# Head-paired mLSTM recurrence stage with four accumulator banks per step, and a new order of the SBUF pools

A Trainium2 kernel in Tile, reviewed for correctness before it was run.

## The reference

~~~python
import math
import jax, jax.numpy as jnp
from jax import lax
import numpy as np
D_MODEL = 1024
BATCH = 1
SEQ = 256
DEPTH = 2
EPS = 1e-6
A_HEADS = 8
A_DHEAD = 64
A_QK = A_HEADS * 2 * A_DHEAD
A_V = A_HEADS * 2 * A_DHEAD
Q_BLOCK = 128
M_HEADS = 8
M_DQK = 64
M_DV = 128
M_QK = M_HEADS * M_DQK
M_V = M_HEADS * M_DV
CONV_K = 4
CHUNK = 64
F_BIAS_OFFSET = 3.0
D_FF = 2816
FFN_SCALE = 0.5
SPLIT_SIZES = [A_QK, A_QK, A_V, M_QK, M_QK, M_V, M_V, M_HEADS, M_HEADS, 2 * D_MODEL]
SPLIT_IDX = [int(v) for v in np.cumsum(SPLIT_SIZES)[:-1]]
C_IN = int(sum(SPLIT_SIZES))
kernel_name = "hybrid_diffattn_mlstm_macaron"
def rmsnorm(x, w):
    xf = x.astype(jnp.float32)
    y = xf * lax.rsqrt(jnp.mean(xf * xf, axis=-1, keepdims=True) + EPS)
    return (y * w.astype(jnp.float32)).astype(x.dtype)
def swiglu(h, w_gu, w_down):
    g, u = jnp.split(h @ w_gu, 2, axis=-1)
    return (jax.nn.silu(g) * u) @ w_down
def causal_depthwise_conv(x, w, b):
    c = x.shape[-1]
    y = lax.conv_general_dilated(x, w[:, None, :].astype(x.dtype), window_strides=(1,),
                                 padding=[(CONV_K - 1, 0)],
                                 dimension_numbers=('NWC', 'WIO', 'NWC'),
                                 feature_group_count=c)
    return y + b
def diff_attention(q, k, v, lam, lam_init, norm_w):
    b_, s_, _ = q.shape
    nb = s_ // Q_BLOCK
    scale = A_DHEAD ** -0.5
    qb = q.reshape(b_, nb, Q_BLOCK, A_HEADS, 2, A_DHEAD).transpose(1, 0, 3, 4, 2, 5)
    kh = k.reshape(b_, s_, A_HEADS, 2, A_DHEAD).transpose(0, 2, 3, 1, 4)
    vh = v.reshape(b_, s_, A_HEADS, 2 * A_DHEAD).transpose(0, 2, 1, 3)
    k_pos = jnp.arange(s_)
    lam32 = lam.astype(jnp.float32)
    def block(args):
        qblk, idx = args
        sc = jnp.einsum('bhmqd,bhmkd->bhmqk', qblk, kh).astype(jnp.float32) * scale
        q_pos = idx * Q_BLOCK + jnp.arange(Q_BLOCK)
        causal = k_pos[None, :] <= q_pos[:, None]
        sc = jnp.where(causal, sc, -jnp.inf)
        p = jax.nn.softmax(sc, axis=-1)
        a = p[:, :, 0] - lam32 * p[:, :, 1]
        return jnp.einsum('bhqk,bhkv->bhqv', a.astype(vh.dtype), vh)
    o = lax.map(block, (qb, jnp.arange(nb)))
    o = o.transpose(1, 0, 3, 2, 4).reshape(b_, s_, A_HEADS, 2 * A_DHEAD)
    o = rmsnorm(o, norm_w) * (1.0 - lam_init)
    return o.reshape(b_, s_, A_V)
def mlstm_chunkwise(q, k, v, ig, fg):
    b_, s_ = q.shape[:2]
    nc = s_ // CHUNK
    f32 = jnp.float32
    def chunk(t, d):
        return t.astype(f32).reshape(b_, nc, CHUNK, M_HEADS, d).transpose(0, 3, 1, 2, 4)
    qc = chunk(q, M_DQK) * (M_DQK ** -0.5)
    kc = chunk(k, M_DQK)
    vc = chunk(v, M_DV)
    igc = ig.astype(f32).reshape(b_, nc, CHUNK, M_HEADS).transpose(0, 3, 1, 2)
    logf = jax.nn.log_sigmoid(fg.astype(f32)).reshape(b_, nc, CHUNK, M_HEADS).transpose(0, 3, 1, 2)
    bcum = jnp.cumsum(logf, axis=-1)
    b_last = bcum[..., -1]
    a = b_last[..., None] - bcum + igc
    m_loc = jnp.max(a, axis=-1)
    w = jnp.exp(a - m_loc[..., None])
    c_loc = jnp.einsum('bhcl,bhcld,bhclv->bhcdv', w, kc, vc)
    n_loc = jnp.einsum('bhcl,bhcld->bhcd', w, kc)
    def step(carry, xs):
        c_st, n_st, m_st = carry
        bl, ml, cl, nl = xs
        m_new = jnp.maximum(bl + m_st, ml)
        sp = jnp.exp(bl + m_st - m_new)
        sl = jnp.exp(ml - m_new)
        c_new = sp[..., None, None] * c_st + sl[..., None, None] * cl
        n_new = sp[..., None] * n_st + sl[..., None] * nl
        return (c_new, n_new, m_new), (c_st, n_st, m_st)
    init = (jnp.zeros((b_, M_HEADS, M_DQK, M_DV), f32),
            jnp.zeros((b_, M_HEADS, M_DQK), f32),
            jnp.zeros((b_, M_HEADS), f32))
    xs = (jnp.moveaxis(b_last, 2, 0), jnp.moveaxis(m_loc, 2, 0),
          jnp.moveaxis(c_loc, 2, 0), jnp.moveaxis(n_loc, 2, 0))
    _, (c_prev, n_prev, m_prev) = lax.scan(step, init, xs)
    c_prev = jnp.moveaxis(c_prev, 0, 2)
    n_prev = jnp.moveaxis(n_prev, 0, 2)
    m_prev = jnp.moveaxis(m_prev, 0, 2)
    tril = jnp.tril(jnp.ones((CHUNK, CHUNK), dtype=bool))
    dmat = bcum[..., :, None] - bcum[..., None, :] + igc[..., None, :]
    dmat = jnp.where(tril, dmat, -jnp.inf)
    m_inter = bcum + m_prev[..., None]
    m_t = jnp.maximum(m_inter, jnp.max(dmat, axis=-1))
    sc_inter = jnp.exp(m_inter - m_t)
    p = jnp.exp(dmat - m_t[..., None]) * jnp.einsum('bhcld,bhcsd->bhcls', qc, kc)
    num = sc_inter[..., None] * jnp.einsum('bhcld,bhcdv->bhclv', qc, c_prev) + \
        jnp.einsum('bhcls,bhcsv->bhclv', p, vc)
    den = sc_inter * jnp.einsum('bhcld,bhcd->bhcl', qc, n_prev) + jnp.sum(p, axis=-1)
    h = num / jnp.maximum(jnp.abs(den), jnp.exp(-m_t))[..., None]
    h = h.transpose(0, 2, 3, 1, 4).reshape(b_, s_, M_HEADS, M_DV)
    return h.astype(q.dtype)
def setup_inputs(seed: int = 0) -> dict:
    key = jax.random.key(seed)
    ks = iter(jax.random.split(key, 32))
    L = DEPTH
    def nrm(shape, scale):
        return scale * jax.random.normal(next(ks), shape, jnp.float32)
    def gain(shape):
        return 1.0 + nrm(shape, 0.05)
    return {
        "x": nrm((BATCH, SEQ, D_MODEL), 1.0),
        "ffn1_norm_pre": gain((L, D_MODEL)),
        "ffn1_w_gu": nrm((L, D_MODEL, 2 * D_FF), D_MODEL ** -0.5),
        "ffn1_w_down": nrm((L, D_FF, D_MODEL), D_FF ** -0.5),
        "ffn1_norm_post": gain((L, D_MODEL)),
        "mix_norm_pre": gain((L, D_MODEL)),
        "w_in": nrm((L, D_MODEL, C_IN), D_MODEL ** -0.5),
        "attn_lam_q1": nrm((L, A_DHEAD), 0.1),
        "attn_lam_k1": nrm((L, A_DHEAD), 0.1),
        "attn_lam_q2": nrm((L, A_DHEAD), 0.1),
        "attn_lam_k2": nrm((L, A_DHEAD), 0.1),
        "attn_norm_w": gain((L, 2 * A_DHEAD)),
        "conv_w": nrm((L, CONV_K, 2 * M_QK), CONV_K ** -0.5),
        "conv_b": nrm((L, 2 * M_QK), 0.02),
        "igate_b": nrm((L, M_HEADS), 0.1),
        "fgate_b": F_BIAS_OFFSET + nrm((L, M_HEADS), 0.5),
        "mlstm_norm_w": gain((L, M_HEADS, M_DV)),
        "w_proj_a": nrm((L, A_V, D_MODEL), A_V ** -0.5),
        "w_proj_m": nrm((L, M_V, D_MODEL), M_V ** -0.5),
        "gate_b": nrm((L, 2 * D_MODEL), 0.01),
        "w_out": nrm((L, D_MODEL, D_MODEL), D_MODEL ** -0.5),
        "mix_norm_post": gain((L, D_MODEL)),
        "ffn2_norm_pre": gain((L, D_MODEL)),
        "ffn2_w_gu": nrm((L, D_MODEL, 2 * D_FF), D_MODEL ** -0.5),
        "ffn2_w_down": nrm((L, D_FF, D_MODEL), D_FF ** -0.5),
        "ffn2_norm_post": gain((L, D_MODEL)),
    }
def reference(x, ffn1_norm_pre, ffn1_w_gu, ffn1_w_down, ffn1_norm_post, mix_norm_pre, w_in,
              attn_lam_q1, attn_lam_k1, attn_lam_q2, attn_lam_k2, attn_norm_w, conv_w, conv_b,
              igate_b, fgate_b, mlstm_norm_w, w_proj_a, w_proj_m, gate_b, w_out, mix_norm_post,
              ffn2_norm_pre, ffn2_w_gu, ffn2_w_down, ffn2_norm_post):
    b_, s_, _ = x.shape
    for l in range(DEPTH):
        h = rmsnorm(x, ffn1_norm_pre[l])
        x = x + FFN_SCALE * rmsnorm(swiglu(h, ffn1_w_gu[l], ffn1_w_down[l]), ffn1_norm_post[l])
        h = rmsnorm(x, mix_norm_pre[l])
        z = h @ w_in[l]
        aq, ak, av, mq, mk, mv, mo, mi, mf, gl = jnp.split(z, SPLIT_IDX, axis=-1)
        lam_init = 0.8 - 0.6 * math.exp(-0.3 * l)
        lam = (jnp.exp(jnp.sum(attn_lam_q1[l] * attn_lam_k1[l]))
               - jnp.exp(jnp.sum(attn_lam_q2[l] * attn_lam_k2[l])) + lam_init)
        ya = diff_attention(aq, ak, av, lam, lam_init, attn_norm_w[l])
        mqk = jax.nn.silu(causal_depthwise_conv(jnp.concatenate([mq, mk], axis=-1), conv_w[l], conv_b[l]))
        mq_c, mk_c = jnp.split(mqk, 2, axis=-1)
        hm = mlstm_chunkwise(mq_c.reshape(b_, s_, M_HEADS, M_DQK),
                             mk_c.reshape(b_, s_, M_HEADS, M_DQK),
                             mv.reshape(b_, s_, M_HEADS, M_DV),
                             mi + igate_b[l], mf + fgate_b[l])
        ym = (jax.nn.sigmoid(mo) * rmsnorm(hm, mlstm_norm_w[l]).reshape(b_, s_, M_V))
        g_a, g_m = jnp.split(jax.nn.sigmoid(gl + gate_b[l]), 2, axis=-1)
        merged = g_a * (ya @ w_proj_a[l]) + g_m * (ym @ w_proj_m[l])
        x = x + rmsnorm(merged @ w_out[l], mix_norm_post[l])
        h = rmsnorm(x, ffn2_norm_pre[l])
        x = x + FFN_SCALE * rmsnorm(swiglu(h, ffn2_w_gu[l], ffn2_w_down[l]), ffn2_norm_post[l])
    return x
_drawn_inputs = setup_inputs
def setup_inputs(seed=0):
    import zlib
    import numpy as np
    out = dict(_drawn_inputs(seed))
    spreads = {}
    factors = {'attn_lam_q2': 3.45, 'conv_b': 3.218, 'igate_b': 64.0, 'gate_b': 8.0}
    for name, (base, spread) in spreads.items():
        noise = np.random.default_rng([zlib.crc32(name.encode()), seed]).standard_normal(out[name].shape)
        drawn = base * np.exp(spread * noise) if base else spread * noise
        out[name] = __import__('jax').numpy.asarray(drawn.astype(out[name].dtype))
    for name, factor in factors.items():
        out[name] = (out[name] * factor).astype(out[name].dtype)
    return out
~~~

## The kernel before

This version passed the check below.

Parts that the change does not touch are left out, as marked.

~~~python
import heapq
import math
from contextlib import ExitStack
import concourse.bass as bass
import concourse.tile as tile
from concourse import mybir
from concourse.masks import make_identity
from concourse._compat import with_exitstack
F32 = mybir.dt.float32
F32R = mybir.dt.float32r
BF16 = mybir.dt.bfloat16
AF = mybir.ActivationFunctionType
ALU = mybir.AluOpType
AX = mybir.AxisListType
P = 128
D = 1024
KD = D // P
T = 2
FF = 2816
FC = 256
NCH = FF // FC
H = 8
EPS = 1e-6
NEG = -1e30
RAW_BUFS = 5
W_BUFS = 8
MM_NS = 216
TR_NS = 107
WARM0 = 5
WARM1 = 2
AHEAD = 4
PACE = 3600
HOLD = 4700
WAIT_FIRST = 3000
WAIT_RMS = 1600
WAIT_XT = 1700
WAIT_XT1 = 2700
WAIT_XT2 = 0
WAIT_MT = 2500
WAIT_HIDDEN = 3200
WAIT_TURN = 5500
# ... lines 42 to 45 left out
WAIT_PROB = 4500
WAIT_PROBT = 2500
WAIT_YA = 4000
WAIT_CONV = 1500
WAIT_NUM = 3200
WAIT_YM = 3800
# ... lines 52 to 54 left out
ATT_STEP1 = 7200
REC_AT0 = 4000
REC_AT1 = 0
REC_STEP0 = 5200
REC_STEP1 = 6000
COLS = 49
class WeightStream:
    def __init__(self, nc, raw, hi, lo):
        self.nc, self.raw_pool, self.hi, self.lo = nc, raw, hi, lo
        self.specs, self.index, self.left, self.raws, self.done = [], {}, [], {}, {}
        self.loaded = self.split = self.retired = 0
        self.last = 0
    def add(self, key, src, dims):
        self.index[key] = len(self.specs)
        self.specs.append((src, dims))
        self.left.append(T * math.prod(dims))
    def _view(self, tile, dims):
# ... lines 72 to 74 left out
    def load_to(self, n):
        while self.loaded < min(n, len(self.specs)):
            i = self.loaded
            src, dims = self.specs[i]
            self.raws[i] = self.raw_pool.tile([P, D], F32, tag="raw", name=f"raw{i}")
            dst = self._view(self.raws[i], dims)
            for s, part in src:
                self.nc.sync.dma_start(out=dst[(slice(None),) + part], in_=s)
            self.loaded += 1
    def split_parts(self, parts):
# ... lines 85 to 88 left out
        self.load_to(i + 1)
        raw = self.raws.pop(i)
        hi = self.hi.tile([P, D], F32R, tag="whi", name=f"whi{i}")
        lo = self.lo.tile([P, D], F32R, tag="wlo", name=f"wlo{i}")
        for at in range(0, m, m // parts):
            c = slice(at, at + m // parts)
            nc.scalar.copy(hi[:, c], raw[:, c])
            yield
            nc.vector.tensor_tensor(lo[:, c], raw[:, c], hi[:, c].bitcast(F32), op=ALU.subtract)
            yield
        self.done[i] = (self._view(hi, dims), self._view(lo, dims))
        self.split += 1
        self.load_to(self.split + RAW_BUFS)
    def split_to(self, n):
        while self.split < min(n, len(self.specs)):
            for _ in self.split_parts(1):
                pass
    def tick(self, now):
        while self.retired < len(self.left) and self.left[self.retired] <= 0:
            self.retired += 1
        if now >= self.last + PACE and self.split < self.retired + W_BUFS:
            self.split_to(self.split + 1)
            self.last = now
# ... lines 112 to 116 left out
class Flow:
    def __init__(self, weights):
        self.now, self.heap, self.count, self.weights = 0, [], 0, weights
    def spawn(self, gen, wait=0):
        task = [False]
        self._push(wait, gen, task)
# ... lines 123 to 126 left out
    def step(self):
# ... lines 128 to 130 left out
            cost, wait = next(gen)
        except StopIteration:
            task[0] = True
            return
        self.now += cost
        self._push(wait, gen, task)
    def ran(self, n):
        self.now += MM_NS * n
        while self.heap and self.heap[0][0] <= self.now:
            self.step()
        self.weights.tick(self.now)
    def need(self, *tasks):
        while not all(t[0] for t in tasks):
            self.step()
@with_exitstack
def kernel_body(ctx: ExitStack, tc: tile.TileContext, I, out):
    nc = tc.nc
    x_in = I["x"]
    L = I["w_in"].shape[0]
    ctx.enter_context(tc.manual_schedule(engines={mybir.EngineType.PE}))
    const = ctx.enter_context(tc.tile_pool(name="const", bufs=1))
    w4 = ctx.enter_context(tc.tile_pool(name="w4", bufs=4))
    wb = ctx.enter_context(tc.tile_pool(name="wb", bufs=2))
    w2 = ctx.enter_context(tc.tile_pool(name="w2", bufs=4))
    w1 = ctx.enter_context(tc.tile_pool(name="w1", bufs=6))
    sm = ctx.enter_context(tc.tile_pool(name="sm", bufs=3))
    xtp = ctx.enter_context(tc.tile_pool(name="xtp", bufs=1))
    raw_pool = ctx.enter_context(tc.tile_pool(name="raw", bufs=RAW_BUFS))
    hi_pool = ctx.enter_context(tc.tile_pool(name="whi", bufs=W_BUFS))
    lo_pool = ctx.enter_context(tc.tile_pool(name="wlo", bufs=W_BUFS))
    big = ctx.enter_context(tc.tile_pool(name="big", bufs=13))
    acc = ctx.enter_context(tc.tile_pool(name="acc", bufs=4, space=bass.MemoryType.PSUM))
    mm = ctx.enter_context(tc.tile_pool(name="mm", bufs=2, space=bass.MemoryType.PSUM))
    tr = ctx.enter_context(tc.tile_pool(name="tr", bufs=2, space=bass.MemoryType.PSUM))
    def bt(nm, dt=F32, n=D):
        return big.tile([P, n], dt, tag="big", name=nm)
    W = WeightStream(nc, raw_pool, hi_pool, lo_pool)
    flow = Flow(W)
    def add_ffn(l, n):
        gu, dn = I[f"ffn{n}_w_gu"][l], I[f"ffn{n}_w_down"][l]
        guv = gu.rearrange("(k p) (g f) -> p k g f", p=P, g=2)
        for c in range(NCH):
            for kp in range(KD // 2):
                src = [(guv[:, 2 * kp + j, :, c * FC:(c + 1) * FC], (j,)) for j in range(2)]
                W.add((l, n, "gu", c, kp), src, (2, 2, FC))
            for k in range(2 * c - 2, 2 * c if c < NCH - 1 else 2 * NCH):
                if k >= 0:
                    W.add((l, n, "dn", k), [(dn[k * P:(k + 1) * P, :], ())], (D,))
    C0 = dict(q=0, k=1024, v=2048, mq=3072, mk=3584, mv=4096, mo=5120, gate=6144, gl=6160)
    CHUNKS = [("q", 0), ("k", 0), ("va", 0), ("vg", 0), ("q", 1), ("k", 1), ("v", 1), ("mq", 0), ("mk", 0),
              ("mv", 0), ("mv", 1), ("mo", 0), ("mo", 1)]
    GLM, GLA = [("gl", 2), ("gl", 3)], [("gl", 0), ("gl", 1)]
    SHAPES = {"va": (4, 256), "vg": (3, 272)}
    def add_chunk(l, c):
        w = I["w_in"][l].rearrange("(k p) c -> p k c", p=P)
        nk, n = SHAPES.get(c[0], (2, 512))
        for k in range(0, KD, nk):
            kk = min(nk, KD - k)
            ks = slice(k, k + kk)
            if c[0] == "vg":
                src = [(w[:, ks, 2304:2560], (slice(None), slice(0, 256))),
                       (w[:, ks, 6144:6160], (slice(None), slice(256, 272)))]
            else:
                at = 2048 if c[0] == "va" else C0[c[0]] + 512 * c[1]
                src = [(w[:, ks, at:at + n], ())]
            W.add((l, "in", c, k // nk), src, (kk, n))
    def add_proj(l, n):
        for k in range(KD):
            W.add((l, n, k), [(I[n][l, k * P:(k + 1) * P, :], ())], (D,))
    for l in range(L):
        add_ffn(l, 1)
# ... lines 202 to 209 left out
    x = const.tile([P, T, D], F32, name="x")
    first_row = const.tile([KD, P], F32, name="first_row")
    for hh in range(2):
        s = slice(512 * hh, 512 * hh + 512)
        nc.sync.dma_start(out=x[:, 0, s], in_=x_in[0, 0:P, s])
        if hh == 0:
            nc.sync.dma_start(out=first_row, in_=I["ffn1_norm_pre"][0].rearrange("(k p) -> k p", p=P))
    idle = w1.tile([P, 384], F32, tag="w1", name="idle")
# ... lines 218 to 220 left out
    ident = const.tile([P, P], F32, name="ident")
    make_identity(nc, ident)
    nhalf = const.tile([P, 16], F32, name="nhalf")
    nc.gpsimd.memset(nhalf, -0.5)
    qmask = const.tile([P, P], F32, name="qmask")
# ... lines 226 to 228 left out
    smask = const.tile([P, P], F32, name="smask")
    nc.gpsimd.memset(smask, 0.0)
    nc.gpsimd.affine_select(out=smask, in_=smask, compare_op=ALU.is_ge, fill=NEG, base=0,
                            pattern=[[1, P]], channel_multiplier=-1)
    econst = const.tile([P, 16], F32, name="econst")
    nc.gpsimd.memset(econst, math.e)
    ones_h = const.tile([H, 256], F32, name="ones_h")
    nc.gpsimd.memset(ones_h, 1.0)
    sel = const.tile([32 + H, H], F32R, name="sel")
    cols = const.tile([P, L * COLS], F32, name="cols")
    lamn = const.tile([P, L], F32, name="lamn")
    gbias = const.tile([P, L, 2 * H], F32, name="gbias")
    def small_operands():
        nc.vector.tensor_tensor(sel, ident[0:32 + H, 0:H], ident[0:32 + H, 32:32 + H], op=ALU.add)
        rows = sm.tile([L * COLS, P], F32, tag="rows", name="rows", bufs=1)
        lamv = w2.tile([P, L, 4, 64], F32, tag="w2", name="lamv")
# ... lines 245 to 255 left out
        pc = tr.tile([P, 512], F32, tag="tr", name="pcols")
        nc.tensor.transpose(out=pc[:, :L * COLS], in_=rows, identity=ident[:L * COLS, :L * COLS])
        nc.vector.tensor_copy(cols, pc[:, :L * COLS])
        for l in range(L):
# ... lines 260 to 262 left out
            dots = sm.tile([P, 2], F32, tag="dots", name=f"dots{l}", bufs=2)
            prod = w1.tile([P, 2, 64], F32, tag="w1", name=f"prod{l}")
# ... lines 265 to 267 left out
            ex = sm.tile([P, 2], F32, tag="dots", name=f"lamexp{l}", bufs=2)
            nc.gpsimd.tensor_tensor(ex, econst[:, 0:2], dots, op=ALU.pow)
            yield 0, 1500
            nc.vector.scalar_tensor_tensor(lamn[:, l:l + 1], ex[:, 1:2], -lam_init, ex[:, 0:1],
                                           op0=ALU.add, op1=ALU.subtract)
        yield 107, 0
    def row(ap, nm):
        b = wb.tile([P, D], F32, tag="wb", name=nm)
        nc.sync.dma_start(out=b, in_=ap.partition_broadcast(P))
        return b
    def split_out(dst_h, dst_l, src, ns):
        nc.scalar.copy(dst_h, src)
        yield 0, 250 + ns
        nc.vector.tensor_tensor(dst_l, src, dst_h.bitcast(F32), op=ALU.subtract)
    def columns_split_out(dst_h, dst_l, src, w, nm):
        s = w2.tile([P, 4, P], F32, tag="w2", name=nm)
        nc.vector.tensor_tensor(s, src, w.unsqueeze(2).broadcast_to([P, 4, P]), op=ALU.mult)
        yield 0, 800
        yield from split_out(dst_h, dst_l, s, 480)
    def scaled_split_out(dst_h, dst_l, src, w):
        nc.scalar.activation(dst_h, src, AF.Copy, scale=w)
        yield 0, 800
        nc.vector.scalar_tensor_tensor(dst_l, src, w, dst_h.bitcast(F32), op0=ALU.mult, op1=ALU.subtract)
    def new_xT(t, nm):
        return tuple(xtp.tile([P, KD, P], F32R, tag=f"xT{p}{t}", name=f"{nm}{p}{t}") for p in "hl")
    def transposes(src, g, nm):
        pt = tr.tile([P, 4, P], F32, tag="tr", name=f"{nm}p{g}")
        for j in range(4):
            k = 4 * g + j
            nc.tensor.transpose(out=pt[:, j, :], in_=src[:, k * P:(k + 1) * P], identity=ident)
        return pt
    def transposed(src, xT, nm):
        pts = []
        for g in range(2):
            pts.append(transposes(src, g, nm))
            yield 4 * TR_NS, 200 + WAIT_XT2
            nc.scalar.copy(xT[0][:, 4 * g:4 * g + 4, :], pts[g])
# ... lines 305 to 308 left out
    def squares(src, scale, nm, halves):
        ss = sm.tile([P, 2], F32, tag="ss", name=f"{nm}_ss")
        for hh in halves:
            junk = w2.tile([P, 512], BF16, tag="junk", name=f"{nm}_j{hh}", bufs=2)
            nc.scalar.activation(junk, src[:, 512 * hh:512 * hh + 512], AF.Square, scale=scale,
                                 accum_out=ss[:, hh:hh + 1])
        return ss
    def rsqrt(dst, ss, eps, nm):
        v = sm.tile([P, 1], F32, tag="rv", name=f"{nm}_v")
# ... lines 318 to 322 left out
    class Sublayer:
# ... lines 324 to 327 left out
        def begin(self):
            self.post = self.pre = None
            if self.pre_row is not None:
                self.rt = sm.tile([P, T], F32, tag="rt", name=f"{self.nm}rt", bufs=2)
# ... lines 332 to 336 left out
        def prepare(self, t):
            self.yw = w4.tile([P, D], F32, tag="w4", name=f"{self.nm}yw{t}")
            self.ss = sm.tile([P, 2], F32, tag="ss", name=f"{self.nm}ss{t}")
        def half(self, t, y, hh, scale):
            s = slice(512 * hh, 512 * hh + 512)
            junk = w2.tile([P, 512], BF16, tag="junk", name=f"{self.nm}_j{t}{hh}", bufs=2)
            nc.scalar.activation(junk, y, AF.Square, scale=scale, accum_out=self.ss[:, hh:hh + 1])
            nc.vector.tensor_tensor(self.yw[:, s], y, self.post[:, s], op=ALU.mult)
        def finish(self, t):
            r = sm.tile([P, 1], F32, tag="rr", name=f"{self.nm}r{t}")
# ... lines 347 to 356 left out
            xw = w4.tile([P, D], F32, tag="w4", name=f"{self.nm}xw{t}")
# ... lines 358 to 380 left out
    def new_y(nm):
        return [acc.tile([P, 512], F32, tag="acc", name=f"{nm}_{hh}") for hh in range(2)]
# ... lines 383 to 399 left out
    def new_ps(nm, ks):
        pool, tag = (mm, "mm") if len(ks) == KD else (acc, "acc")
        return pool.tile([P, 512], F32, tag=tag, name=nm)
    def ffn(l, n, sub_in, so):
        hT = {}
        tasks = {}
        def hidden(c, t, ps, rt):
            sg = w1.tile([P, FC], F32, tag="w1", name=f"sg{l}{n}_{c}_{t}")
            nc.scalar.activation(sg, ps[:, 0:FC], AF.Silu, scale=rt)
            yield 0, 600
            hh = w1.tile([P, FC], F32, tag="w1", name=f"hh{l}{n}_{c}_{t}")
            nc.vector.scalar_tensor_tensor(hh, ps[:, FC:], rt, sg, op0=ALU.mult, op1=ALU.mult)
            yield 0, WAIT_HIDDEN
            pt = tr.tile([P, 2, P], F32, tag="tr", name=f"hp{l}{n}_{c}_{t}")
# ... lines 414 to 418 left out
        def gu(c, t, ks):
# ... lines 420 to 426 left out
            if ks[-1] == KD - 1:
                flow.need(sub_in.rests[t])
                if t == 0:
                    hT[c] = [big.tile([P, T, 2, P], F32R, tag="big", name=f"hT{p}{l}{n}_{c}") for p in "hl"]
# ... lines 431 to 449 left out
    def mix(l, sub_in, so):
        cb = l * COLS
        rt = sub_in.rt
        rq = sm.tile([P, T], F32, tag="rq", name=f"rq{l}", bufs=2)
        rh = sm.tile([P, T], F32, tag="rh", name=f"rh{l}", bufs=2)
# ... lines 455 to 489 left out
        def to_T(dst, scale, g, nm):
            dst[g] = bt(f"{nm}T{l}_{g}").rearrange("p (h q) -> p h q", h=4)
            def turn(t, ps):
                s = w2.tile([P, 512], F32, tag="w2", name=f"{nm}{l}_{g}_{t}")
                nc.scalar.activation(s, ps, AF.Copy, scale=scale[:, t:t + 1])
                yield 0, WAIT_TURN
                pt = tr.tile([P, 4, P], F32, tag="tr", name=f"{nm}p{l}_{g}_{t}")
# ... lines 497 to 503 left out
        gsb = sm.tile([P, T, 2 * H], F32, tag="gsb", name=f"gsb{l}", bufs=1)
        nM = sm.tile([32 + H, 384], F32R, tag="nM", name=f"nM{l}", bufs=1)
        nMh, nMl = nM[0:H, :], nM[32:32 + H, :]
        gtok = sm.tile([P, T, H], F32, tag="gtok", name=f"gtok{l}", bufs=1)
        em = sm.tile([P, T, H], F32, tag="em", name=f"em{l}", bufs=1)
        def gates():
            nc.vector.tensor_scalar_mul(nM.rearrange("p (a b) -> p a b", a=3),
                                        smask[0:32 + H, :].unsqueeze(1).broadcast_to([32 + H, 3, P]), 0.0)
            def s16(nm):
                return sm.tile([P, T, H], F32, tag="s16", name=f"{nm}{l}", bufs=8)
# ... lines 514 to 532 left out
            gp = tr.tile([P, 512], F32, tag="tr", name=f"gp{l}")
# ... lines 534 to 536 left out
            gT = w2.tile([H, 512], F32, tag="w2", name=f"gT{l}")
            F, g, M, m = (w1.tile([H, 256], F32, tag="w1", name=f"{n}{l}") for n in ("Fc", "gg", "Mx", "mt"))
# ... lines 539 to 551 left out
            gp2 = tr.tile([P, 512], F32, tag="tr", name=f"gp2{l}")
            for t in range(T):
                nc.tensor.transpose(out=gp2[:, t * H:(t + 1) * H], in_=g[:, t * P:(t + 1) * P],
                                    identity=ident[:H, :H])
                nc.tensor.transpose(out=gp2[:, 16 + t * H:16 + (t + 1) * H], in_=m[:, t * P:(t + 1) * P],
                                    identity=ident[:H, :H])
            yield 4 * TR_NS, 200
            nc.vector.tensor_copy(gtok.rearrange("p t h -> p (t h)"), gp2[:, 0:16])
            nc.scalar.activation(em.rearrange("p t h -> p (t h)"), gp2[:, 16:32], AF.Exp, scale=-1.0)
            yield 0, 400
            nc.vector.tensor_scalar_mul(em, em, 32.0)
        def v0(half):
            def handle(t, ps):
                dst = v[0][:, t, 2 * half:2 * half + 2, :].rearrange("p h d -> p (h d)")
                nc.scalar.activation(dst, ps[:, 0:256], AF.Copy, scale=rt[:, t:t + 1])
                if half:
                    nc.vector.scalar_tensor_tensor(gsb[:, t, :], ps[:, 256:272], rt[:, t:t + 1], gbias[:, l, :],
                                                   op0=ALU.mult, op1=ALU.add)
            return handle
        def v1(t, ps):
            nc.scalar.activation(v[1][:, t].rearrange("p h d -> p (h d)"), ps, AF.Copy, scale=rt[:, t:t + 1])
        def group_norm(src, g, mul, eps, nm):
            sq = w4.tile([P, T, 4, P], F32, tag="w4", name=f"{nm}sq{l}_{g}")
            yield 0, 200
            nc.scalar.activation(sq, src, AF.Square)
            yield 0, 1200
            ss = sm.tile([P, 8], F32, tag="ss8", name=f"{nm}ss{l}_{g}")
            nc.vector.reduce_sum(ss, sq.rearrange("p t h v -> p (t h) v"), axis=AX.X)
            nc.vector.tensor_scalar(ss, ss, mul, eps, op0=ALU.mult, op1=ALU.add)
            r = sm.tile([P, 8], F32, tag="rr8", name=f"{nm}r{l}_{g}")
            nc.gpsimd.tensor_tensor(r, ss, nhalf[:, :8], op=ALU.pow)
            yield 0, 3400
            nc.vector.tensor_tensor(src, src, r.rearrange("p (t h) -> p t h", t=T).unsqueeze(3).broadcast_to([P, T, 4, P]),
                                    op=ALU.mult)
        def join(key, n, then, wait):
            joins[key] = joins.get(key, 0) + 1
            if joins[key] == n:
                tasks[key] = flow.spawn(then, wait)
        def attend(h, o):
            g, hh = divmod(h, 4)
            nm = f"{l}_{h}"
            q, k, va = qT[g], kT[g], v[g]
            S = [acc.tile([P, 512], F32, tag="acc", name=f"S{nm}_{mp}") for mp in range(2)]
            d1 = [S[mp][:, 0:2 * P] for mp in range(2)]
            d0 = [S[mp][:, 2 * P:3 * P] for mp in range(2)]
            nmx = sm.tile([P, T, 2], F32, tag="nmx", name=f"nmx{nm}")
            p1 = w2.tile([P, 2, 2 * P], F32, tag="w2", name=f"p1{nm}")
            p0 = w1.tile([P, 2, P], F32, tag="w1", name=f"p0{nm}")
            sums = sm.tile([P, T, 2], F32, tag="sums", name=f"sums{nm}")
            def scores(queries, keys, out):
                for mp in range(2):
                    r = slice(64 * mp, 64 * mp + 64)
                    nc.tensor.matmul(out[mp], lhsT=q[r, hh, queries], rhs=k[r, hh, keys], start=True, stop=True)
            def maxima(mp):
                dg = S[mp][:, P:3 * P].rearrange("p (b k) -> p b k", b=2)
                nc.vector.tensor_tensor(dg, dg, qmask.unsqueeze(1).broadcast_to([P, 2, P]), op=ALU.add)
                nc.vector.tensor_reduce(nmx[:, 1, mp:mp + 1], d1[mp], axis=AX.X, op=ALU.max, negate=True)
                nc.vector.tensor_reduce(nmx[:, 0, mp:mp + 1], d0[mp], axis=AX.X, op=ALU.max, negate=True)
            def exps(mp):
                nc.scalar.activation(p1[:, mp, :], d1[mp], AF.Exp, bias=nmx[:, 1, mp:mp + 1],
                                     accum_out=sums[:, 1, mp:mp + 1])
                nc.scalar.activation(p0[:, mp, :], d0[mp], AF.Exp, bias=nmx[:, 0, mp:mp + 1],
                                     accum_out=sums[:, 0, mp:mp + 1])
            scores(slice(P, 2 * P), slice(0, 2 * P), d1)
            yield 860, 0
            scores(slice(0, P), slice(0, P), d0)
            maxima(0)
            yield 430, 200
# ... lines 620 to 625 left out
            rec = sm.tile([P, T, 2], F32, tag="rec", name=f"rec{nm}")
            nc.vector.reciprocal(rec, sums)
            ratio = sm.tile([P, T], F32, tag="ratio", name=f"ratio{nm}")
            nc.vector.scalar_tensor_tensor(ratio, sums[:, :, 0], lamn[:, l:l + 1], rec[:, :, 1],
                                           op0=ALU.mult, op1=ALU.mult)
            a = w1.tile([P, 3, P], F32, tag="w1", name=f"a{nm}")
            nc.vector.scalar_tensor_tensor(a[:, 0, :], p0[:, 1, :], ratio[:, 0:1], p0[:, 0, :],
                                           op0=ALU.mult, op1=ALU.add)
            nc.vector.scalar_tensor_tensor(a[:, 1:3, :].rearrange("p b k -> p (b k)"), p1[:, 1, :],
                                           ratio[:, 1:2], p1[:, 0, :], op0=ALU.mult, op1=ALU.add)
            yield 0, WAIT_PROB if h else WAIT_PROB0
            pt = tr.tile([P, 3, P], F32, tag="tr", name=f"apt{nm}")
            for j in range(3):
                nc.tensor.transpose(out=pt[:, j, :], in_=a[:, j, :], identity=ident)
            yield 3 * TR_NS, 200
            aT = w1.tile([P, 3, P], F32, tag="w1", name=f"aT{nm}")
            nc.scalar.copy(aT, pt)
            yield 0, WAIT_PROBT
            po = tr.tile([P, T, P], F32, tag="tr", name=f"po{nm}")
            nc.tensor.matmul(po[:, 0, :], lhsT=aT[:, 0, :], rhs=va[:, 0, hh, :], start=True, stop=True)
            nc.tensor.matmul(po[:, 1, :], lhsT=aT[:, 1, :], rhs=va[:, 0, hh, :], start=True, stop=False)
            nc.tensor.matmul(po[:, 1, :], lhsT=aT[:, 2, :], rhs=va[:, 1, hh, :], start=False, stop=True)
            yield 640, 200
            nc.vector.tensor_tensor(o[:, :, hh, :], po, rec[:, :, 0:1].broadcast_to([P, T, P]), op=ALU.mult)
            join(("ya", g), 4, attended(g, o), 0)
        def attended(g, o):
# ... lines 652 to 654 left out
            for t in range(T):
                pt = tr.tile([P, 4, P], F32, tag="tr", name=f"ypt{l}_{g}_{t}")
                for j in range(4):
                    nc.tensor.transpose(out=pt[:, j, :], in_=o[:, t, j, :], identity=ident)
                yield 4 * TR_NS, 200
                yh, yl = (z[:, t].rearrange("p h q -> p (h q)") for z in yaT[g])
                yield from scaled_split_out(yh, yl, pt.rearrange("p h q -> p (h q)"), cols[:, cb + 40:cb + 41])
        def conv(c, base):
            s = w4.tile([P, T, 512], F32, tag="w4", name=f"{c[0]}{l}")
            def turn():
                for jp in range(2):
                    pt = tr.tile([P, 2, T * P], F32, tag="tr", name=f"{c[0]}p{l}_{jp}")
                    for j in range(2):
                        for t in range(T):
                            q = 2 * jp + j
                            nc.tensor.transpose(out=pt[:, j, t * P:(t + 1) * P], in_=s[:, t, q * P:(q + 1) * P],
                                                identity=ident)
                    yield 4 * TR_NS, 200
                    if base == 0:
                        qk[jp] = bt(f"qk{l}_{jp}").rearrange("p (i q) -> p i q", i=4)
                    ys, w = {}, {}
                    for j in range(2):
                        i = base + 2 * jp + j
                        w[j] = [cols[:, cb + 8 * n + i:cb + 8 * n + i + 1] for n in range(4)]
                        bias = cols[:, cb + 32 + i:cb + 33 + i]
                        ys[j] = w1.tile([P, T * P], F32, tag="w1", name=f"cv{l}_{i}")
                        nc.scalar.activation(ys[j], pt[:, j, :], AF.Identity, scale=w[j][3], bias=bias)
                    for n in (2, 1, 0):
                        yield 0, 800
                        for j in range(2):
                            o = 3 - n
                            nc.vector.scalar_tensor_tensor(ys[j][:, o:], pt[:, j, :T * P - o], w[j][n], ys[j][:, o:],
                                                           op0=ALU.mult, op1=ALU.add)
                    yield 0, 1000
                    th = w2.tile([P, 2, T * P], F32, tag="w2", name=f"ct{l}_{base}_{jp}")
                    for j in range(2):
                        nc.scalar.activation(th[:, j, :], ys[j], AF.Tanh, scale=0.5)
                    yield 0, 700
                    for j in range(2):
                        nc.vector.scalar_tensor_tensor(qk[jp][:, base // 2 + j, :], th[:, j, :], 1.0, ys[j],
                                                       op0=ALU.add, op1=ALU.mult)
            def handle(t, ps):
                nc.scalar.activation(s[:, t, :], ps, AF.Copy, scale=rt[:, t:t + 1])
                if t == 1:
                    tasks[c[0]] = flow.spawn(turn(), WAIT_CONV)
            chunk(c, handle)
        def to_mv(g):
            mv[g] = bt(f"mv{l}_{g}", n=T * 4 * (P + 1)).rearrange("p (t h v) -> p t h v", t=T, h=4)
            nc.gpsimd.memset(mv[g][:, :, :, P:], 1.0)
            def handle(t, ps):
                nc.scalar.activation(mv[g][:, t, :, 0:P], ps.rearrange("p (h d) -> p h d", h=4), AF.Copy,
                                     scale=rt[:, t:t + 1])
            return handle
        def recur(h):
            g, hh = divmod(h, 4)
            nm = f"{l}_{h}"
            A, S = (acc.tile([P, 512], F32, tag="acc", name=f"{n}{nm}") for n in ("zA", "zS"))
            nc.tensor.matmul(A[:, 0:384], lhsT=sel[:, h:h + 1].broadcast_to([32 + H, P]), rhs=nM, start=True, stop=True)
            r = slice(64 * (h % 2), 64 * (h % 2) + 64)
            qc, kc = qk[g][r, hh // 2, :], qk[g][r, 2 + hh // 2, :]
            nc.tensor.matmul(S[:, 0:256], lhsT=kc[:, 0:P], rhs=qc, start=True, stop=True)
            nc.tensor.matmul(S[:, 256:384], lhsT=kc[:, P:], rhs=qc[:, P:], start=True, stop=True)
            yield 800, 200
            dg = A.rearrange("p (a b) -> p a b", a=2)[:, :, 0:P]
            nc.vector.tensor_tensor(dg, dg, smask.unsqueeze(1).broadcast_to([P, 2, P]), op=ALU.add)
            yield 0, 500
            p = w1.tile([P, 384], F32, tag="w1", name=f"mp{nm}")
            nc.scalar.activation(p[:, 0:256], A[:, 0:256], AF.Exp, bias=gtok[:, 0, h:h + 1])
            nc.scalar.activation(p[:, 256:384], A[:, 256:384], AF.Exp, bias=gtok[:, 1, h:h + 1])
            yield 0, 900
            ps = w1.tile([P, 384], F32, tag="w1", name=f"mps{nm}")
            nc.vector.tensor_tensor(ps, S[:, 0:384], p, op=ALU.mult)
            yield 0, WAIT_NUM
            m = mv[g]
            num = tr.tile([P, T, 256], F32, tag="tr", name=f"num{nm}")
            e = P + 1
            nc.tensor.matmul(num[:, 0, 0:e], lhsT=ps[:, 0:P], rhs=m[:, 0, hh, :], start=True, stop=True)
            nc.tensor.matmul(num[:, 1, 0:e], lhsT=ps[:, P:2 * P], rhs=m[:, 0, hh, :], start=True, stop=False)
            nc.tensor.matmul(num[:, 1, 0:e], lhsT=ps[:, 2 * P:], rhs=m[:, 1, hh, :], start=False, stop=True)
            yield 640, 200
            dn = sm.tile([P, T], F32, tag="dn", name=f"dn{nm}")
            nc.vector.tensor_tensor(dn, num[:, :, P], em[:, :, h], op=ALU.max)
            nc.vector.scalar_tensor_tensor(dn, num[:, :, P], -1.0, dn, op0=ALU.mult, op1=ALU.max)
            rc = sm.tile([P, T], F32, tag="rc", name=f"rc{nm}")
            nc.vector.reciprocal(rc, dn)
            if g not in hm:
                hm[g] = bt(f"hm{l}_{g}").rearrange("p (t h v) -> p t h v", t=T, h=4)
            nc.vector.tensor_tensor(hm[g][:, :, hh, :], num[:, :, 0:P], rc.unsqueeze(2).broadcast_to([P, T, P]),
                                    op=ALU.mult)
            join(("hm", g), 4, normed(g), 0)
        def normed(g):
            yield from group_norm(hm[g], g, 4.0 / P, 4.0 * EPS, "hn")
            join(("ym", g), 2, gated(g), 200)
        def gated(g):
            hs = hm[g].rearrange("p t h v -> p t (h v)")
            ms = mo[g].rearrange("p t h v -> p t (h v)")
            nc.vector.scalar_tensor_tensor(hs, ms, 1.0, hs, op0=ALU.add, op1=ALU.mult)
            yield 0, WAIT_YM
            ymT[g] = tuple(bt(f"ym{p}{l}_{g}", F32R).rearrange("p (t h q) -> p t h q", t=T, h=4) for p in "hl")
            for t in range(T):
                pt = tr.tile([P, 4, P], F32, tag="tr", name=f"mpt{l}_{g}_{t}")
                for j in range(4):
                    nc.tensor.transpose(out=pt[:, j, :], in_=hm[g][:, t, j, :], identity=ident)
                yield 4 * TR_NS, 200
                c = cb + 41 + 4 * g
                yield from columns_split_out(ymT[g][0][:, t], ymT[g][1][:, t], pt, cols[:, c:c + 4], f"yms{l}_{g}_{t}")
        def to_mo(g):
# ... lines 762 to 766 left out
            return handle
        def spread(first, heads, start, step):
            for i, h in enumerate(heads):
                flow.spawn(first(h), start + step * i)
        def need_joined(key):
            while key not in tasks:
                flow.step()
            flow.need(tasks[key])
        chunk(("q", 0), to_T(qT, rq, 0, "q"))
        so.load()
        chunk(("k", 0), to_T(kT, rt, 0, "k"))
        v[0] = bt(f"v{l}_0").rearrange("p (t h d) -> p t h d", t=T, h=4)
        chunk(("va", 0), v0(0))
        chunk(("vg", 0), v0(1))
        tasks["gates"] = flow.spawn(gates(), WAIT_GATE0)
        o0 = w4.tile([P, T, 4, P], F32, tag="w4", name=f"o{l}_0")
        spread(lambda h: attend(h, o0), range(0, 4), ATT_AT0, ATT_STEP0)
        chunk(("q", 1), to_T(qT, rq, 1, "q"))
        chunk(("k", 1), to_T(kT, rt, 1, "k"))
        v[1] = bt(f"v{l}_1").rearrange("p (t h d) -> p t h d", t=T, h=4)
        chunk(("v", 1), v1)
        need_joined(("ya", 0))
        o1 = w4.tile([P, T, 4, P], F32, tag="w4", name=f"o{l}_1")
        spread(lambda h: attend(h, o1), range(4, 8), ATT_AT1, ATT_STEP1)
        conv(("mq", 0), 0)
        conv(("mk", 0), 4)
        chunk(("mv", 0), to_mv(0))
        flow.need(tasks["gates"], tasks["mq"], tasks["mk"])
        spread(recur, range(0, 4), REC_AT0, REC_STEP0)
        chunk(("mv", 1), to_mv(1))
        spread(recur, range(4, 8), REC_AT1, REC_STEP1)
        chunk(("mo", 0), to_mo(0))
        chunk(("mo", 1), to_mo(1))
        def gate_row(i):
            b = w2.tile([P, 512], F32, tag="gb", name=f"gb{l}_{i}", bufs=2)
            nc.sync.dma_start(out=b, in_=I["gate_b"][l, 512 * i:512 * i + 512].partition_broadcast(P))
            return b
        gb = {i: gate_row(i) for i in (2, 3)}
        ma, gm = {}, {}
        def to_ma(t, y, hh):
            s = slice(512 * hh, 512 * hh + 512)
            nc.scalar.copy(ma[t][:, s], y)
        def ma_tile(t):
            ma[t] = bt(f"ma{l}_{t}")
        def to_gate(i):
            s = slice(512 * (i % 2), 512 * (i % 2) + 512)
            def gate(t, ps):
                z = w2.tile([P, 512], F32, tag="w2", name=f"gz{l}_{i}_{t}")
                nc.vector.scalar_tensor_tensor(z, ps, rt[:, t:t + 1], gb[i], op0=ALU.mult, op1=ALU.add)
                yield 0, 1000
                if i < 2:
                    nc.scalar.activation(z, z, AF.Tanh, scale=0.5)
                    yield 0, 800
                    nc.vector.scalar_tensor_tensor(ma[t][:, s], z, 1.0, ma[t][:, s], op0=ALU.add, op1=ALU.mult)
                else:
                    if i == 2:
                        gm[t] = bt(f"gm{l}_{t}")
                    nc.scalar.activation(gm[t][:, s], z, AF.Tanh, scale=0.5)
            def handle(t, ps):
                tasks["gate", i, t] = flow.spawn(gate(t, ps))
            return handle
        for i in (2, 3):
# ... lines 829 to 837 left out
        need_joined(("ym", 1))
        flow.need(tasks["gate", 1, 0])
        mT, merged, u = [None] * T, [[None], [None]], {}
        def u_tile(t):
            u[t] = w4.tile([P, D], F32, tag="w4", name=f"mu{l}_{t}")
        def merge(t, y, hh):
            s = slice(512 * hh, 512 * hh + 512)
            nc.vector.scalar_tensor_tensor(u[t][:, s], gm[t][:, s], 1.0, y, op0=ALU.add, op1=ALU.mult)
            nc.vector.tensor_tensor(u[t][:, s], u[t][:, s], ma[t][:, s], op=ALU.add)
        def merge_done(t):
            mT[t] = new_xT(t, f"mT{l}")
            merged[t][0] = flow.spawn(transposed(u[t], mT[t], f"mT{l}_{t}"), WAIT_MT)
        dense_tail(*proj("w_proj_m", lambda t, k: tuple(z[:, t, k % 4, :] for z in ymT[k // 4]), [(), ()]),
                   u_tile, merge, merge_done)
# ... lines 852 to 862 left out
    first_cols = const.tile([P, KD], F32, name="first_cols")
    def first(t):
        stages = []
        for g in range(2):
            pt = transposes(x[:, t, :], g, f"x0T{t}")
            ks = slice(4 * g, 4 * g + 4)
            yield 4 * TR_NS, 0
            stages.append(columns_split_out(sub.xT[t][0][:, ks, :], sub.xT[t][1][:, ks, :], pt, first_cols[:, ks],
# ... lines 871 to 889 left out
    def keep_busy(n):
        pi = tr.tile([P, 512], F32, tag="tr", name=f"idle{n}")
        for _ in range(n):
            nc.tensor.matmul(pi[:, 0:P], lhsT=idle[:, 0:P], rhs=idle[:, P:2 * P], start=True, stop=True)
    with tc.manual_schedule(engines={mybir.EngineType.Activation, mybir.EngineType.DVE}):
        keep_busy(WARM0)
        pc = tr.tile([P, 512], F32, tag="tr", name="pfirst")
        nc.tensor.transpose(out=pc[:, :KD], in_=first_row, identity=ident[:KD, :KD])
        nc.vector.tensor_copy(first_cols, pc[:, :KD])
        sub.tasks[0] = flow.spawn(first(0))
        flow.need(sub.tasks[0])
    keep_busy(WARM1)
    sub.tasks[1] = flow.spawn(first(1), WAIT_FIRST)
    sub.rests = sub.tasks
    flow.spawn(small_operands(), 40000)
    for i, (l, n) in enumerate(order):
        so = subs[i]
# ... lines 907 to 912 left out
_INS = ["x", "ffn1_norm_pre", "ffn1_w_gu", "ffn1_w_down", "ffn1_norm_post", "mix_norm_pre", "w_in",
# ... lines 914 to 916 left out
_OUTS = [((1, 256, 1024), "float32")]
def kernel(**inputs):
# ... lines 919 to 925 left out
    for name in _INS:
        a = _np.ascontiguousarray(inputs[name])
        arrays[f"in_{name}_dram"] = a
        args[name] = nc.dram_tensor(f"in_{name}_dram", a.shape, _mybir.dt.from_np(a.dtype), kind="ExternalInput").ap()
    shape, dtype = _OUTS[0]
    out = nc.dram_tensor("out_0_dram", shape, _mybir.dt.from_np(_np.dtype(dtype)), kind="ExternalOutput").ap()
# ... lines 932 to 936 left out
~~~

## The change

The mLSTM stage now handles two heads per task. `recur(i)` issues both gate broadcasts and then alternates the score matmuls of the two heads, which lie on partitions 0–63 and 64–127, so that neighbouring matmuls use different row halves of the PE array. Each head's numerator and normalisation move into a separate task, `recurred`, spawned when that head's weighted scores are ready. The SBUF pools are also declared in another order, with the large pools and weight pools before the work pools.

~~~diff
--- before.py
+++ after.py
@@ -148,18 +148,18 @@
     x_in = I["x"]
     L = I["w_in"].shape[0]
     ctx.enter_context(tc.manual_schedule(engines={mybir.EngineType.PE}))
     const = ctx.enter_context(tc.tile_pool(name="const", bufs=1))
+    big = ctx.enter_context(tc.tile_pool(name="big", bufs=13))
+    xtp = ctx.enter_context(tc.tile_pool(name="xtp", bufs=1))
+    raw_pool = ctx.enter_context(tc.tile_pool(name="raw", bufs=RAW_BUFS))
+    hi_pool = ctx.enter_context(tc.tile_pool(name="whi", bufs=W_BUFS))
+    lo_pool = ctx.enter_context(tc.tile_pool(name="wlo", bufs=W_BUFS))
     w4 = ctx.enter_context(tc.tile_pool(name="w4", bufs=4))
     wb = ctx.enter_context(tc.tile_pool(name="wb", bufs=2))
     w2 = ctx.enter_context(tc.tile_pool(name="w2", bufs=4))
     w1 = ctx.enter_context(tc.tile_pool(name="w1", bufs=6))
     sm = ctx.enter_context(tc.tile_pool(name="sm", bufs=3))
-    xtp = ctx.enter_context(tc.tile_pool(name="xtp", bufs=1))
-    raw_pool = ctx.enter_context(tc.tile_pool(name="raw", bufs=RAW_BUFS))
-    hi_pool = ctx.enter_context(tc.tile_pool(name="whi", bufs=W_BUFS))
-    lo_pool = ctx.enter_context(tc.tile_pool(name="wlo", bufs=W_BUFS))
-    big = ctx.enter_context(tc.tile_pool(name="big", bufs=13))
     acc = ctx.enter_context(tc.tile_pool(name="acc", bufs=4, space=bass.MemoryType.PSUM))
     mm = ctx.enter_context(tc.tile_pool(name="mm", bufs=2, space=bass.MemoryType.PSUM))
     tr = ctx.enter_context(tc.tile_pool(name="tr", bufs=2, space=bass.MemoryType.PSUM))
     def bt(nm, dt=F32, n=D):
@@ -704,28 +704,38 @@
             def handle(t, ps):
                 nc.scalar.activation(mv[g][:, t, :, 0:P], ps.rearrange("p (h d) -> p h d", h=4), AF.Copy,
                                      scale=rt[:, t:t + 1])
             return handle
-        def recur(h):
+        def recur(i):
+            g = i // 2
+            As, Ss = ([acc.tile([P, 512], F32, tag="acc", name=f"{n}{l}_{2 * i + j}") for j in range(2)]
+                      for n in ("zA", "zS"))
+            for j in range(2):
+                nc.tensor.matmul(As[j][:, 0:384], lhsT=sel[:, 2 * i + j:2 * i + j + 1].broadcast_to([32 + H, P]), rhs=nM,
+                                 start=True, stop=True)
+            for cols_out, src, dst in ((slice(0, 256), slice(0, P), slice(0, 2 * P)),
+                                       (slice(256, 384), slice(P, 2 * P), slice(P, 2 * P))):
+                for j in range(2):
+                    r = slice(64 * j, 64 * j + 64)
+                    nc.tensor.matmul(Ss[j][:, cols_out], lhsT=qk[g][r, 2 + i % 2, src], rhs=qk[g][r, i % 2, dst],
+                                     start=True, stop=True)
+            yield 1100, 200
+            pss = []
+            for j in range(2):
+                A, h = As[j], 2 * i + j
+                dg = A.rearrange("p (a b) -> p a b", a=2)[:, :, 0:P]
+                nc.vector.tensor_tensor(dg, dg, smask.unsqueeze(1).broadcast_to([P, 2, P]), op=ALU.add)
+                yield 0, 500
+                p = w1.tile([P, 384], F32, tag="w1", name=f"mp{l}_{h}")
+                nc.scalar.activation(p[:, 0:256], A[:, 0:256], AF.Exp, bias=gtok[:, 0, h:h + 1])
+                nc.scalar.activation(p[:, 256:384], A[:, 256:384], AF.Exp, bias=gtok[:, 1, h:h + 1])
+                yield 0, 900
+                ps = w1.tile([P, 384], F32, tag="w1", name=f"mps{l}_{h}")
+                nc.vector.tensor_tensor(ps, Ss[j][:, 0:384], p, op=ALU.mult)
+                flow.spawn(recurred(h, ps), WAIT_NUM)
+        def recurred(h, ps):
             g, hh = divmod(h, 4)
             nm = f"{l}_{h}"
-            A, S = (acc.tile([P, 512], F32, tag="acc", name=f"{n}{nm}") for n in ("zA", "zS"))
-            nc.tensor.matmul(A[:, 0:384], lhsT=sel[:, h:h + 1].broadcast_to([32 + H, P]), rhs=nM, start=True, stop=True)
-            r = slice(64 * (h % 2), 64 * (h % 2) + 64)
-            qc, kc = qk[g][r, hh // 2, :], qk[g][r, 2 + hh // 2, :]
-            nc.tensor.matmul(S[:, 0:256], lhsT=kc[:, 0:P], rhs=qc, start=True, stop=True)
-            nc.tensor.matmul(S[:, 256:384], lhsT=kc[:, P:], rhs=qc[:, P:], start=True, stop=True)
-            yield 800, 200
-            dg = A.rearrange("p (a b) -> p a b", a=2)[:, :, 0:P]
-            nc.vector.tensor_tensor(dg, dg, smask.unsqueeze(1).broadcast_to([P, 2, P]), op=ALU.add)
-            yield 0, 500
-            p = w1.tile([P, 384], F32, tag="w1", name=f"mp{nm}")
-            nc.scalar.activation(p[:, 0:256], A[:, 0:256], AF.Exp, bias=gtok[:, 0, h:h + 1])
-            nc.scalar.activation(p[:, 256:384], A[:, 256:384], AF.Exp, bias=gtok[:, 1, h:h + 1])
-            yield 0, 900
-            ps = w1.tile([P, 384], F32, tag="w1", name=f"mps{nm}")
-            nc.vector.tensor_tensor(ps, S[:, 0:384], p, op=ALU.mult)
-            yield 0, WAIT_NUM
             m = mv[g]
             num = tr.tile([P, T, 256], F32, tag="tr", name=f"num{nm}")
             e = P + 1
             nc.tensor.matmul(num[:, 0, 0:e], lhsT=ps[:, 0:P], rhs=m[:, 0, hh, :], start=True, stop=True)
@@ -791,11 +801,11 @@
         conv(("mq", 0), 0)
         conv(("mk", 0), 4)
         chunk(("mv", 0), to_mv(0))
         flow.need(tasks["gates"], tasks["mq"], tasks["mk"])
-        spread(recur, range(0, 4), REC_AT0, REC_STEP0)
+        spread(recur, range(0, 2), REC_AT0, 2 * REC_STEP0)
         chunk(("mv", 1), to_mv(1))
-        spread(recur, range(4, 8), REC_AT1, REC_STEP1)
+        spread(recur, range(2, 4), REC_AT1, 2 * REC_STEP1)
         chunk(("mo", 0), to_mo(0))
         chunk(("mo", 1), to_mo(1))
         def gate_row(i):
             b = w2.tile([P, 512], F32, tag="gb", name=f"gb{l}_{i}", bufs=2)
~~~

## The check

The check is the build for the chip, then a run in the instruction-level simulator with its race detector on. The run must end, and the outputs must be finite and agree with the reference within bounds. The ways it can end:

A. it passes
B. a data race: two accesses to the same memory (SBUF, PSUM or DRAM) that nothing orders, a PSUM bank conflict among them
C. a semaphore race: a wait that different increments can meet, or an increment or clear that is not ordered with a wait and can change what the wait sees
D. deadlock or hang: instructions wait on each other for ever, whether the build finds the cycle, the simulator stops, or the run times out
E. NaN or inf turns up in an output or on the way
F. wrong values: finite, but they differ from the reference by more than the check allows
G. a read of memory that was never written or still holds another tile's data, or an access out of bounds
H. the build refuses the kernel: no space, an operand or instruction that the hardware rules do not allow, or a check of the builder such as low-precision accumulation
I. the chip stops the program with an error

## The review, before the run

**Indices.** With h = 2i+j, the old `hh // 2` equals `i % 2`, `h // 4` equals `i // 2`, and `h % 2` equals `j`. The S blocks (0:256 from keys 0:P, 256:384 from keys P:2P against queries P:2P) match the old ones. Safe.

**Numerics and PSUM flags.** Every A and S matmul has `start=True, stop=True`, and nothing accumulates across them. Each `[P, 512]` F32 tile fills one 2 KiB bank. acc 4 + mm 2 + tr 2 gives the eight banks the Trainium skill's PSUM page lists. The alternating row halves write different banks, as `scores` in `attend` already does. Safe.

**SBUF.** The pool sizes are unchanged and only the order moves, so running out of space is unlikely. No new uninitialised read: A is written on 0:384, and the mask touches 0:128 and 256:384.

**Races.** All tiles come from pools and dependencies are tracked. `recurred` receives `ps` as an argument, so late binding is not a problem.

**`big` pool.** The last pair starts 12000 after the spread, where the last head used to start at 18000, so `qk` and `mv` free earlier. Safe.

**acc against attention and projections.** The attention score tiles should be consumed before `recur(0)`. The pairs start before the `w_proj_a` accumulators open. Probably safe.

**acc against another `recur`: the least trusted place.** One `recur` now takes all four `acc` slots; before, two heads fitted together. PE order is manual, so a second pair's matmuls wait in line until the first pair's tiles free.

The spreads overlap. Let t0 be the time of the first spread.
- `recur(1)` is due at 4000 + 2·5200 = t0+14400.
- `chunk(("mv", 1), ...)` costs about 48·216 = 10368, if each k takes three products.
- Added to that are 1100 for `recur(0)`, 640 for each `recurred`, and perhaps 856 for the transposes in `attended(1)`.
- It therefore ends near t0+12100 to 13600, and `recur(2)` starts there because `REC_AT1 = 0`.
- `recur(2)` adds 1100 to `flow.now`, so `recur(1)` often falls due at once, before `recur(2)` has traced its mask add.

Suppose the PE order is A4 A5 S4 S5 A2 A3 S2 S3. The slots free in this order:
- A4 after its exps into `mp4`;
- S4 after `mps4`;
- A5 after `mp5`;
- S5 after `mps5`.

A2 and A3 take the first two slots, so S2 cannot be written before the exps into `mp5`. Yet `mp` and `mps` share tag `w1`, whose tiles are first written in code order. If the trace puts `mps2` ahead of `mp5`, the cycle closes: `mps2` needs S2, S2 needs A5 freed by `mp5`, and `mp5` must follow `mps2`. Six `w1` buffers do not help, because the order itself blocks.

Let Y be `flow.now` after `recur(1)` follows `recur(2)` at once. `recur(2)`'s mask add, due earlier, runs late at Y, so `mp5` is due about Y+1900. `mps2` is due about Y+200+500+900 = Y+1600. With `flow.ran(3)` (648 per call), `mps2` is taken from the heap first. With `flow.ran(6)` the rounding puts `mp5` first and the build survives. With no extra cost during the `mv` chunk, `recur(2)`'s mask add comes before `recur(1)` and the order is also good. The chunk loop and the attention offsets are not shown, so this cannot be settled exactly. The step constants were merely doubled, both layers run the pattern, and no line such as `flow.need` keeps two pairs apart.

**`w1` against `recurred`.** `mps` tiles are held until the `num` matmul, spawned 3200 later. For `recur(0)` that comes before or beside the next pair's matmuls, so no cycle appears there.

**tr.** `num` is consumed by DVE work that needs no later PE instruction. Safe.

Chances: A 0.42, B 0.02, C 0.01, D 0.49, E 0.01, F 0.02, G 0.01, H 0.02, I 0.00.
Forecast: D.

## The result

The version deadlocked.

~~~text
DeadlockException: Deadlock detected!
Tile nM1_7622 (needed by I-8005, InstTensorScalarPtr from kernel.py::510) is waiting for a slot of tag 'nM' of pool 'sm' (bufs=1); all of that tag's slots are held by nM0_1808.
Tile gb0_0_3688 (needed by I-3689, InstDMACopy from kernel.py::812) is waiting for a slot of tag 'gb' of pool 'w2' (bufs=2); all of that tag's slots are held by gb0_2_3597, gb0_3_3599.
Tile s3post_4639 (needed by I-4640, InstDMACopy from kernel.py::276) is waiting for a slot of tag 'wb' of pool 'wb' (bufs=2); all of that tag's slots are held by s2post_1951, s2pre_1953.
Tile whi115_3527 (needed by I-3529, InstTensorCopy from kernel.py::95) is waiting for a slot of tag 'whi' of pool 'whi' (bufs=8); all of that tag's slots are held by whi107_3224, whi108_3257, whi109_3304, whi110_3343, whi111_3352, whi112_3400, whi113_3445, whi114_3481.
Tile raw120_3531 (needed by I-3532, InstDMACopy from kernel.py::82) is waiting for a slot of tag 'raw' of pool 'raw' (bufs=5); all of that tag's slots are held by raw115_3347, raw116_3356, raw117_3404, raw118_3449, raw119_3485.
Tile zS0_3_3289 (needed by I-3293, InstMatmult from kernel.py::719) is waiting for a slot of tag 'acc' of pool 'acc' (bufs=4); all of that tag's slots are held by zA0_3_3287, zA0_5_3277, zS0_2_3288, zS0_5_3279.
If the tiles on a line above must be live at the same time, raise bufs= for their tag or give some of them another tag.
  line 942, in kernel: with _tile.TileContext(nc) as tc:
~~~

## The repair

A later version passed the same check. Against the failing version:

~~~diff
--- before.py
+++ after.py
@@ -480,18 +480,19 @@
             def weights(k, used):
                 return W.get((l, n, k), used)
             for t in range(T):
                 for k in range(KD // 2):
                     dense(ys[t], operand(t, k), weights(k, D), k == 0, False)
             return ys, KD, range(KD // 2, KD), operand, weights
         qT, kT, v, qk, mv, hm, mo = ({} for _ in range(7))
         yaT, ymT = {}, {}
         joins = {}
+        pairs = [False] * (H // 2)
         tasks = {}
         def to_T(dst, scale, g, nm):
             dst[g] = bt(f"{nm}T{l}_{g}").rearrange("p (h q) -> p h q", h=4)
             def turn(t, ps):
                 s = w2.tile([P, 512], F32, tag="w2", name=f"{nm}{l}_{g}_{t}")
                 nc.scalar.activation(s, ps, AF.Copy, scale=scale[:, t:t + 1])
                 yield 0, WAIT_TURN
                 pt = tr.tile([P, 4, P], F32, tag="tr", name=f"{nm}p{l}_{g}_{t}")
                 for j in range(4):
@@ -701,43 +702,45 @@
         def to_mv(g):
             mv[g] = bt(f"mv{l}_{g}", n=T * 4 * (P + 1)).rearrange("p (t h v) -> p t h v", t=T, h=4)
             nc.gpsimd.memset(mv[g][:, :, :, P:], 1.0)
             def handle(t, ps):
                 nc.scalar.activation(mv[g][:, t, :, 0:P], ps.rearrange("p (h d) -> p h d", h=4), AF.Copy,
                                      scale=rt[:, t:t + 1])
             return handle
         def recur(i):
             g = i // 2
+            while i and not pairs[i - 1]:
+                yield 0, 300
             As, Ss = ([acc.tile([P, 512], F32, tag="acc", name=f"{n}{l}_{2 * i + j}") for j in range(2)]
                       for n in ("zA", "zS"))
             for j in range(2):
                 nc.tensor.matmul(As[j][:, 0:384], lhsT=sel[:, 2 * i + j:2 * i + j + 1].broadcast_to([32 + H, P]), rhs=nM,
                                  start=True, stop=True)
             for cols_out, src, dst in ((slice(0, 256), slice(0, P), slice(0, 2 * P)),
                                        (slice(256, 384), slice(P, 2 * P), slice(P, 2 * P))):
                 for j in range(2):
                     r = slice(64 * j, 64 * j + 64)
                     nc.tensor.matmul(Ss[j][:, cols_out], lhsT=qk[g][r, 2 + i % 2, src], rhs=qk[g][r, i % 2, dst],
                                      start=True, stop=True)
             yield 1100, 200
-            pss = []
             for j in range(2):
                 A, h = As[j], 2 * i + j
                 dg = A.rearrange("p (a b) -> p a b", a=2)[:, :, 0:P]
                 nc.vector.tensor_tensor(dg, dg, smask.unsqueeze(1).broadcast_to([P, 2, P]), op=ALU.add)
                 yield 0, 500
                 p = w1.tile([P, 384], F32, tag="w1", name=f"mp{l}_{h}")
                 nc.scalar.activation(p[:, 0:256], A[:, 0:256], AF.Exp, bias=gtok[:, 0, h:h + 1])
                 nc.scalar.activation(p[:, 256:384], A[:, 256:384], AF.Exp, bias=gtok[:, 1, h:h + 1])
                 yield 0, 900
                 ps = w1.tile([P, 384], F32, tag="w1", name=f"mps{l}_{h}")
                 nc.vector.tensor_tensor(ps, Ss[j][:, 0:384], p, op=ALU.mult)
                 flow.spawn(recurred(h, ps), WAIT_NUM)
+            pairs[i] = True
         def recurred(h, ps):
             g, hh = divmod(h, 4)
             nm = f"{l}_{h}"
             m = mv[g]
             num = tr.tile([P, T, 256], F32, tag="tr", name=f"num{nm}")
             e = P + 1
             nc.tensor.matmul(num[:, 0, 0:e], lhsT=ps[:, 0:P], rhs=m[:, 0, hh, :], start=True, stop=True)
             nc.tensor.matmul(num[:, 1, 0:e], lhsT=ps[:, P:2 * P], rhs=m[:, 0, hh, :], start=True, stop=False)
             nc.tensor.matmul(num[:, 1, 0:e], lhsT=ps[:, 2 * P:], rhs=m[:, 1, hh, :], start=False, stop=True)
~~~

## Which parts matter

Each of these was run through the same check:

- only the part of the repair at lines 489 to 489 (from `tasks = {}`) of the failing version: deadlocked, as before
- only the part of the repair at lines 722 to 722 (from `pss = []`) of the failing version: deadlocked, as before
- the repair without its part at lines 710 to 710 (from `As, Ss = ([acc.tile([P, 512], F32, tag="acc", name=f"{n}{l}_{2 * i + j`) of the failing version: deadlocked, as before
- the repair without its part at lines 722 to 722 (from `pss = []`) of the failing version: passed the check

## Why

**The fault.** One `recur(i)` now takes all four `acc` banks: `As` and `Ss` each make two tiles, and the pool has `bufs=4`. Nothing made one pair wait for another. `spread(recur, range(0, 2), REC_AT0, 2 * REC_STEP0)` and `spread(recur, range(2, 4), REC_AT1, 2 * REC_STEP1)` place pairs by estimated time only. `recur(1)` is due 14400 after the first spread, and `recur(2)` is due as soon as the second spread is reached.

**Code order, counted from the numbers.** The printed zA0_5_3277 and zS0_5_3279 give heads 4 and 5 the tiles 3276 to 3279. Six matmuls fill 3280 to 3285. Heads 2 and 3 follow with tiles 3286 to 3289 and matmuls 3290 to 3295. So `recur(1)` was traced directly behind the matmuls of `recur(2)`, before any reader of that pair's banks. I-3293 is the fourth matmul of the later pair: the first block of zS0_3.

**The cycle.** The waiter zS0_3 comes last in code order. Two holders, zA0_5 and zS0_5, belong to the earlier pair; zA0_3 and zS0_2 stand just ahead of it in its own pair. Since zA0_5 and zS0_5 keep two slots, zA0_2, zA0_3 and zS0_2 shared the other two. zA0_2 is no longer held, so its exps ran and zS0_2 took a freed slot. Then no holder can leave:

- zS0_2 is freed by the product into `mps0_2`, which reads columns 0:384. Columns 256:384 are written by I-3294. PE order is manual, and I-3294 stands behind the waiting I-3293.
- zA0_3 is freed by the exps into `mp0_3`. That tile follows `mps0_2` in tag `w1`, whose tiles are first written in code order.
- zA0_5 is freed by the exps into `mp0_5`, and zS0_5 by `mps0_5` after it. They are stuck if `mps0_2` was traced ahead of `mp0_5`. After a back-to-back start the due times put it about 300 ahead.

That last link is inferred. The message has no `w1` line, which fits a tile waiting for its turn and not for space.

The lines for nM, gb, wb, whi and raw read as a queue behind the stopped PE. The hint to raise `bufs=` has no room in PSUM: acc 4, mm 2 and tr 2 already make eight banks.

**The repair.** The working line is `while i and not pairs[i - 1]:` with its `yield 0, 300`. `pairs[i] = True` is set after both products of a pair have been traced. A later pair's matmuls are then traced after every reader of the earlier pair's four banks, and its `w1` tiles are first written after theirs. By reading, those readers need no PE instruction traced after the later pair's matmuls, so the banks come free. This is a cure: it removes the cycle and changes no buffer count.

The runs agree. The repair without the wait deadlocked, and adding only the `pairs` definition deadlocked. Deleting `pss = []` is unrelated: that deletion alone deadlocked, and the repair without it passed. Leaving out only `pairs[i] = True` was not run; by reading, `recur(1)` would then poll without end. The reordered SBUF pools stayed in the passing version, and no link of the cycle depends on their order.

**Not settled.** The traced order of `mps0_2` and `mp0_5` is not printed. Whether issuing both blocks of one head's S before the other head's would have been enough was not run. What the wait costs in time is not shown.

## On a chip

The builder raised this on leaving `TileContext`, so there was no finished program for a chip to run. One link would bind any in-order PE: the bank of zS0_2 is released after the product that needs I-3294, which stands behind the waiting I-3293. The other three holders are kept by the order of first writes in `w1`, which is a rule of the builder, so another order of those writes might have given a program that runs. What the builder found is an unsatisfiable set of dependencies, which the Trainium skill's "Debugging Trainium Hangs" gives as a cause of hangs. No chip run is shown.

## The review in hindsight

The forecast was right. The deciding step was to count that one `recur` fills `acc`, then to compare due times: `recur(2)` comes first and "adds 1100 to `flow.now`, so `recur(1)` often falls due at once". The instruction numbers confirm exactly that order. Treating `w1` first-write order as a resource separate from slot count, with `mps2` ahead of `mp5`, also fits the message.

One step is wrong in detail: "A2 and A3 take the first two slots, so S2 cannot be written before the exps into `mp5`." It overlooks that A2 itself is released by the exps into `mp2`. The message shows zS0_2 holding a slot and zS0_3 waiting. What really blocks `mps2` is PE order: the `for cols_out` loop writes the first block of both heads before the second block of either, so the second block of S2 stands behind the first write of S3. Reading those two nested loops beside `Ss[j][:, 0:384]` would have shown it.

The remark that no line such as `flow.need` keeps two pairs apart named the gap that the repair fills.

## What to carry to other kernels

When a change makes one task take every slot of a tag, check every other place that starts such a task: a second one should be ordered behind the readers of the first by code, not by estimated times. Under a manual engine order, follow each holder to the instruction that frees it and ask whether that needs anything behind the waiter, including the rest of a tile written in interleaved pieces. Do the same for a second tag used by the readers, since its first writes keep code order even when slots are free.
